# A change to a kernel

A Trainium2 kernel in Tile. Each change is traced through the code before it is run; then its result is given, and at the end why.

## The inputs

From the reference program:

~~~python
D_MODEL = 1024
BATCH = 1
SEQ = 1024
DEPTH = 2
DEC_BATCH = 8
DEC_SEQ = 1
PAST_LEN = 8192
PAGE_SIZE = 128
H_RET = 4
RET_DK = 128
RET_DV = 128
RET_W = H_RET * RET_DV
RET_CHUNK = 128
GM_GROUPS = 4
GM_CH = 128
GM_W = GM_GROUPS * GM_CH
GMLP_CHUNK = 128
MIX_W = RET_W + GM_W
IN_W = 4 * RET_W + 2 * GM_W
D_FF = 2048
CONV_W = 3
ROPE_BASE = 10000.0
EPS = 1e-6
kernel_name = "hybrid_retention_gmlp_convffn_step"
_drawn_inputs = setup_inputs
def setup_inputs(seed: int = 0) -> dict:
    key = jax.random.key(seed)
    ks = jax.random.split(key, 24)
    def nrm(k, shape, s):
        return jax.random.normal(k, shape, jnp.float32) * s
    D = D_MODEL
    return {
        "x_prompt": nrm(ks[0], (BATCH, SEQ, D), 1.0),
        "x_sample": nrm(ks[1], (DEC_BATCH, DEC_SEQ, D), 1.0),
        "state_ret": nrm(ks[2], (DEPTH, DEC_BATCH, H_RET, RET_DK, RET_DV), 0.5),
        "state_conv": nrm(ks[3], (DEPTH, DEC_BATCH, CONV_W - 1, 2 * D_FF), 1.0),
        "c_prompt": nrm(ks[4], (BATCH, D), 1.0),
        "c_sample": nrm(ks[5], (DEC_BATCH, D), 1.0),
        "w_ada": nrm(ks[6], (DEPTH, D, 6 * D), D ** -0.5),
        "b_ada": nrm(ks[7], (DEPTH, 6 * D), 0.01),
        "g_mix": 1.0 + nrm(ks[8], (DEPTH, D), 0.01),
        "w_in": nrm(ks[9], (DEPTH, D, IN_W), D ** -0.5),
        "ret_gn_gain": 1.0 + nrm(ks[10], (DEPTH, RET_W), 0.01),
        "gmlp_ln_gain": 1.0 + nrm(ks[11], (DEPTH, GM_W), 0.01),
        "w_s": nrm(ks[12], (DEPTH, GM_GROUPS, GMLP_CHUNK, GMLP_CHUNK), GMLP_CHUNK ** -0.5),
        "b_s": 1.0 + nrm(ks[13], (DEPTH, GM_GROUPS, GMLP_CHUNK), 0.1),
        "w_out": nrm(ks[14], (DEPTH, MIX_W, D), MIX_W ** -0.5),
        "g_ffn": 1.0 + nrm(ks[15], (DEPTH, D), 0.01),
        "w_up": nrm(ks[16], (DEPTH, D, 2 * D_FF), D ** -0.5),
        "conv_w": nrm(ks[17], (DEPTH, CONV_W, 2 * D_FF), CONV_W ** -0.5),
        "conv_b": nrm(ks[18], (DEPTH, 2 * D_FF), 0.01),
        "w_down": nrm(ks[19], (DEPTH, D_FF, D), D_FF ** -0.5),
        "g_final": 1.0 + nrm(ks[20], (D,), 0.01),
    }
def setup_inputs(seed=0):
    import zlib
    import numpy as np
    out = dict(_drawn_inputs(seed))
    spreads = {}
    factors = {'g_mix': 5.33,
     'ret_gn_gain': 8.0,
     'gmlp_ln_gain': 5.633,
     'g_ffn': 5.493,
     'conv_b': 7.856,
     'g_final': 5.91}
    for name, (base, spread) in spreads.items():
        noise = np.random.default_rng([zlib.crc32(name.encode()), seed]).standard_normal(out[name].shape)
        drawn = base * np.exp(spread * noise) if base else spread * noise
        out[name] = __import__('jax').numpy.asarray(drawn.astype(out[name].dtype))
    for name, factor in factors.items():
        out[name] = (out[name] * factor).astype(out[name].dtype)
    return out
~~~

## The kernel

This version passes the check below. Parts that the changes do not touch are left out, as marked.

~~~python
from contextlib import ExitStack
import concourse.bass as bass
import concourse.tile as tile
from concourse import mybir
from concourse._compat import with_exitstack
F32 = mybir.dt.float32
F32R = mybir.dt.float32r
I32 = mybir.dt.int32
ACTF = mybir.ActivationFunctionType
ALU = mybir.AluOpType
AX = mybir.AxisListType
DEPTH = 2
D = 1024
SEQ = 1024
NB = 8
T = SEQ + NB
CW = 344
NC3 = 3
KT = 8
DFF = 2048
# ... lines 21 to 31 stand in the diff
        self.ready, self.done = 0, False
class Side:
    def __init__(self):
        self.q, self.now = [], 0
    def add(self, gen, after=(), prio=1):
        t = Task(gen, tuple(after), prio)
        i = 0
        while i < len(self.q) and self.q[i].prio <= prio:
# ... lines 40 to 65 stand in the diff
    nc = tc.nc
    cp = ctx.enter_context(tc.tile_pool(name="const", bufs=1))
    lp = ctx.enter_context(tc.tile_pool(name="layer", bufs=1))
    tp = ctx.enter_context(tc.tile_pool(name="slots", bufs=NSLOT))
    sp = ctx.enter_context(tc.tile_pool(name="small", bufs=2))
    pb = ctx.enter_context(tc.tile_pool(name="pbig", bufs=2, space=bass.MemoryType.PSUM))
    pq = ctx.enter_context(tc.tile_pool(name="pside", bufs=2, space=bass.MemoryType.PSUM))
    side = Side()
    count = [0]
    def slot(name, dt=F32):
        count[0] += 1
        return tp.tile([128, SLOT], dt, tag="t", name=f"{name}_{count[0]}")
    def big():
        count[0] += 1
        return pb.tile([128, NC3, 512], F32, tag="big", name=f"big_{count[0]}")
    def sps():
        count[0] += 1
# ... lines 83 to 89 stand in the diff
    ones_m = cp.tile([128, 32], F32, name="ones_m")
    eye8 = cp.tile([8, 8], F32, name="eye8")
    eyeb = cp.tile([128, 8, 8], F32, name="eyeb")
    masks = cp.tile([128, 4, 128], F32, name="masks")
    dec = cp.tile([128, 16], F32, name="dec")
    pars = cp.tile([128, DEPTH, NPAR], F32, name="pars")
    gf = cp.tile([128, 8], F32, name="gf")
    X = cp.tile([128, KT, T], F32, name="X")
    XS = cp.tile([128, KT, NB], F32, name="XS")
    ACS = cp.tile([128, KT, NB], F32, name="ACS")
# ... lines 100 to 153 stand in the diff
        nc.tensor.matmul(out, whi, rlo, start=False, stop=False)
        nc.tensor.matmul(out, wlo, rhi, start=False, stop=stop)
    def block(ps, whi, wlo, rhi, rlo, start, stop):
        for c in range(NC3):
            s = slice(c * CW, (c + 1) * CW)
            nc.tensor.matmul(ps[:, c, 0:CW], whi, rhi[:, s], start=start, stop=False)
        for c in range(NC3):
            s = slice(c * CW, (c + 1) * CW)
            nc.tensor.matmul(ps[:, c, 0:CW], whi, rlo[:, s], start=False, stop=False)
        for c in range(NC3):
# ... lines 164 to 216 stand in the diff
            out=y.bitcast(I32), in0=x.bitcast(I32), scalar1=-0.5, scalar2=float(0x5F1FFFF9),
            op0=ALU.mult, op1=ALU.add)
        tt(out=t, in0=y, in1=y, op=ALU.mult)
        stt(out=t, in0=t, scalar=-0.703952253, in1=x, op0=ALU.mult, op1=ALU.mult)
        stt(out=y, in0=t, scalar=0.703952253 * 2.38924456, in1=y, op0=ALU.add, op1=ALU.mult)
        tt(out=t, in0=y, in1=y, op=ALU.mult)
        tt(out=t, in0=t, in1=x, op=ALU.mult)
        stt(out=t, in0=t, scalar=-10.0 / 3.0, in1=t, op0=ALU.add, op1=ALU.mult)
# ... lines 225 to 239 stand in the diff
                nc.gpsimd.tensor_tensor(out=g, in0=ACS, in1=gate[:, :, 1:9], op=ALU.mult)
# ... lines 241 to 316 stand in the diff
                        out=xs, in0=ps[:, j, 0:n], scalar=gt[:, m, 0:1], in1=xs, op0=ALU.mult, op1=ALU.add)
                if c == 2:
                    sl = slice(ms[0], ms[-1] + 1)
# ... lines 320 to 325 stand in the diff
        def __init__(self, l, mod):
            self.l, self.mod, self.raw, self.i = l, mod, {}, 0
        def issue(self, upto):
            while self.i < min(upto, 48):
                t = slot("ada")
                nc.sync.dma_start(out=t[:, 0:1024], in_=w_ada[self.l, self.i // 8, self.i % 8])
                self.raw[self.i] = t
                self.i += 1
        def part(self, p, ahead):
            mod = self.mod
            ps = sps()
            for k in range(KT):
                i = p * 8 + k
                self.issue(min(i + ahead, (p + 1) * 8))
                w = self.raw.pop(i)
                for j in range(4):
                    nc.tensor.matmul(
                        ps[32 * j:32 * j + 32, 0:256], scond[:, k, :], w[:, j * 256:(j + 1) * 256],
                        start=(k == 0), stop=(k == KT - 1), tile_position=(0, 32 * j))
                yield
            t = small([128, 256], "adat")
            nc.scalar.activation(out=t, in_=ps[:, 0:256], func=ACTF.Copy)
            yield 2
            ps = sps()
            for n in range(2):
                nc.tensor.transpose(ps[:, n * 128:(n + 1) * 128], t[:, n * 128:(n + 1) * 128], ident)
            src = ps[:, 0:256].rearrange("p (n j b) -> p j n b", n=2, j=4)[:, :, :, 0:9]
            bias = pars[:, self.l, P_ADA + p * 8:P_ADA + (p + 1) * 8].rearrange("p (j n) -> p j n", n=2)
            nc.vector.tensor_tensor(
                out=mod[:, p].rearrange("p (j n) b -> p j n b", n=2), in0=src,
                in1=bias.unsqueeze(3).to_broadcast([128, 4, 2, 9]), op=ALU.add)
            if p in (1, 4):
                g0 = P_GMIX if p == 1 else P_GFFN
                gb = pars[:, self.l, g0:g0 + 8].unsqueeze(2).to_broadcast([128, 8, 9])
                nc.vector.scalar_tensor_tensor(
                    out=mod[:, p], in0=mod[:, p], scalar=1.0, in1=gb, op0=ALU.add, op1=ALU.mult)
    mods = [cp.tile([128, 6, 8, 9], F32, name=f"mod{l}") for l in range(DEPTH)]
    adas = [Ada(l, mods[l]) for l in range(DEPTH)]
    def col(l, c):
        return pars[:, l, c:c + 1]
    def halves(src, dst, evac):
        for hf in range(2):
            ps = sps()
            for q in range(4):
                t0 = (hf * 4 + q) * 128
# ... lines 371 to 373 left out
    def split_act(mix):
        hi, lo = slot("ahi", F32R), slot("alo", F32R)
# ... lines 376 to 378 left out
    class Head:
        def __init__(self, l, h, cos, sin):
            self.l, self.h, self.cos, self.sin = l, h, cos, sin
            self.tasks = []
# ... lines 383 to 404 left out
        def evacs(self):
            return [self.evac_v, self.evac_k, self.evac_q, self.evac_g]
# ... lines 407 to 422 left out
        def task_k(self):
            h = self.h
            kt = slot("kt")
            yield 4
            def ev(hf, ps):
                nc.scalar.activation(
                    out=kt[:, hf * 512:(hf + 1) * 512], in_=ps, func=ACTF.Identity, scale=dec[:, h:h + 1])
# ... lines 430 to 436 stand in the diff
            S = self.S[:, 0:1024].rearrange("p (c e) -> p c e", c=8)
            for hf in range(2):
                ps = sps()
                for q in range(4):
                    t = slice((hf * 4 + q) * 128, (hf * 4 + q + 1) * 128)
# ... lines 442 to 487 left out
        def task_q(self):
# ... lines 489 to 494 left out
            for hf in range(2):
                ps = sps()
                for q in range(4):
                    t = slice((hf * 4 + q) * 128, (hf * 4 + q + 1) * 128)
                    nc.tensor.matmul(ps[:, q * 128:(q + 1) * 128], self.k[:, t], self.q[:, t], start=True, stop=True)
                nc.vector.tensor_tensor(
                    out=at[:, hf * 512:(hf + 1) * 512].rearrange("p (c i) -> p c i", c=4),
                    in0=ps.rearrange("p (c i) -> p c i", c=4),
# ... lines 503 to 509 stand in the diff
                    c = hf * 4 + q
                    t = slice(c * 128, (c + 1) * 128)
# ... lines 512 to 524 left out
        def task_o(self):
            l, h = self.l, self.h
            mix = slot("mix")
            gain = col(l, P_GN + h)
            yield 2
            def ev(hf, ps):
                s = slice(hf * 512, (hf + 1) * 512)
                nc.vector.scalar_tensor_tensor(
                    out=mix[:, s], in0=ps, scalar=gain, in1=self.g[:, s], op0=ALU.mult, op1=ALU.mult)
            yield from halves(self.o, mix, ev)
            ps = sps()
            nc.tensor.transpose(ps[:, 0:8], self.os, ident[0:8, 0:8])
            nc.vector.scalar_tensor_tensor(
# ... lines 538 to 545 stand in the diff
            nc.scalar.activation(out=v3(self.vv), in_=ps[:, :, 0:CW], func=ACTF.Gelu_apprx_tanh)
            self.tasks.append(side.add(self.task_v()))
        def evac_u(self, ps):
            self.u = slot("u")
            nc.scalar.activation(out=v3(self.u), in_=ps[:, :, 0:CW], func=ACTF.Gelu_apprx_tanh)
            self.tasks.append(side.add(self.task_s(), after=self.tasks))
        def evacs(self):
            return [self.evac_vv, self.evac_u]
# ... lines 554 to 570 left out
        def task_v(self):
            l, g = self.l, self.g
            self.vn = slot("vn")
            yield 2
            def ev(hf, ps):
                self.layer_norm(ps, 128, 4, self.vn[:, hf * 512:(hf + 1) * 512])
# ... lines 577 to 592 stand in the diff
            mix, tmp = slot("mix"), slot("tmp")
            yield 2
            for hf in range(2):
                ps = sps()
# ... lines 597 to 609 left out
    class Ffn:
        def __init__(self, l, cbs, acol):
            self.l, self.cbs, self.acol = l, cbs, acol
            self.f, self.tasks = {}, {}
        def get(self, *ps):
            side.drain(*[self.tasks[p] for p in ps])
            return [tuple(t[:, 0:T] for t in self.f.pop(p)) for p in ps]
# ... lines 617 to 633 left out
        def evac_b(self, ps, p):
            c1, c2 = self.c1, self.conv(ps, 16 + p)
            def rest():
                yield 2
                nc.vector.tensor_tensor(out=c2[:, 0:T], in0=c2[:, 0:T], in1=c1[:, 0:T], op=ALU.mult)
                hi, lo = slot("ahi", F32R), slot("alo", F32R)
                nc.scalar.activation(out=hi[:, 0:T], in_=c2[:, 0:T], func=ACTF.Copy)
                yield 2
                nc.vector.tensor_tensor(
                    out=lo[:, 0:T], in0=c2[:, 0:T], in1=hi.bitcast(F32)[:, 0:T], op=ALU.subtract)
                self.f[p] = (hi, lo)
            self.tasks[p] = side.add(rest())
        def evacs(self, p):
# ... lines 647 to 653 stand in the diff
        nc.gpsimd.dma_start(out=dec, in_=cdec)
        nc.gpsimd.dma_start(out=eye8, in_=eye8_d)
        nc.gpsimd.dma_start(out=eyeb, in_=eyeb_d)
        nc.gpsimd.dma_start(out=gf, in_=gfin)
        nc.gpsimd.dma_start(out=XS, in_=xT[:, :, SEQ:T])
        nc.vector.memset(ones_m, RS / D)
        nc.scalar.activation(out=scond, in_=craw, func=ACTF.Silu)
# ... lines 661 to 710 stand in the diff
            if l == 0:
                for p in range(2, 6):
                    ada_t[p] = side.add(adas[0].part(p, 3), after=list(ada_t.values())[-1:], prio=2)
# ... lines 714 to 749 stand in the diff
                if p == 0:
                    joint(ffn.evacs(0), norms)
                    if l + 1 < DEPTH:
                        for q in range(6):
# ... lines 754 to 770 stand in the diff
    import concourse.bacc as _bacc
    import concourse.tile as _tile
    from concourse import mybir as _mybir
    from concourse.bass_utils import run_bass_kernel_spmd as _run
    a = {k: np.asarray(v) for k, v in inputs.items()}
    f32 = np.float32
    L = DEPTH
    def feat(x):
        return np.moveaxis(x.reshape(x.shape[:-1] + (-1, 128)), -1, -2)
    x_all = np.concatenate([a["x_prompt"][0], a["x_sample"][:, 0]], 0)
    xT = x_all.T.reshape(8, 128, T).transpose(1, 0, 2)
    c_all = np.concatenate([a["c_prompt"], a["c_sample"], np.zeros((23, D), f32)], 0)
    cT = c_all.T.reshape(8, 128, 32).transpose(1, 0, 2)
# ... lines 784 to 792 stand in the diff
    wsT = a["w_s"].transpose(0, 3, 1, 2)
    par = np.concatenate([
        feat(a["g_mix"]), feat(a["g_ffn"]), feat(a["ret_gn_gain"]), feat(a["gmlp_ln_gain"]),
# ... lines 796 to 802 stand in the diff
    rope = np.stack([np.concatenate([cos, cos], 0), np.concatenate([-sin, sin], 0)])
    i = np.arange(128, dtype=np.float64)
    g = np.array(GAMMA, np.float64)
# ... lines 806 to 808 left out
    cdec = np.concatenate([s * g[None, :] ** (127.0 - i[:, None]), qd, RS * qd * qd, np.zeros((128, 4))], 1)
    ident = np.eye(128)
# ... lines 811 to 825 stand in the diff
    for name, v in ins.items():
        v = np.ascontiguousarray(v)
        arrays[f"in_{name}"] = v
        args.append(nc.dram_tensor(f"in_{name}", v.shape, _mybir.dt.from_np(v.dtype), kind="ExternalInput").ap())
    for name, shape in outs.items():
        args.append(nc.dram_tensor(f"out_{name}", shape, F32, kind="ExternalOutput").ap())
# ... lines 832 to 838 left out
    return (
        np.ascontiguousarray(y[None, :SEQ]),
        np.ascontiguousarray(y[SEQ:, None]),
        np.ascontiguousarray(o["rp"][:, None]),
# ... lines 843 to 847 stand in the diff
~~~

## The check

Each version is built for the chip and then run in the instruction-level simulator with its race detector on. The run must end, and the outputs must be finite and agree with the reference within bounds. A version can fail by a data race, a semaphore race, a deadlock, NaN or inf, wrong values, a read of memory that it has not written, or a refusal by the build. The simulator fills memory that was never written with NaN and refuses most reads of bytes that still belong to an earlier tile. Tile gives a tile its slot at its first write; tiles of one tag take their slots in the order in which the code first writes them, while other ready work may be reordered; a deadlock over slots is found when the kernel is built.

## Change 1, to the kernel above

~~~diff
--- before.py
+++ after.py
@@ -21,11 +21,18 @@
 EPS = 1e-6
 PAST = 8192
 SLOT = T + 2
-NSLOT = 20
+NSLOT = 21
 QW = CW // 4
 RS = 64.0 / 9.0
 GAMMA = [1.0 - 2.0 ** (-5.0 - h) for h in range(4)]
 P_GMIX, P_GFFN, P_GN, P_LN, P_CW, P_CB, P_ADA, P_W00, P_B0, NPAR = 0, 8, 16, 20, 24, 120, 152, 200, 204, 208
+OUT_GROUPS = ((0, 1, 4), (5, 2), (3, 6, 7))
+DOWN_GROUPS = ((0, 1), (2, 3), (4, 5), (6, 7), (8, 9), (10, 11, 12), (13, 14, 15))
+DOWN_AFTER = {2: 0, 4: 1, 6: 2, 8: 3, 10: 4, 15: 5}
+GROUPS3 = ((0, 1, 2), (3, 4, 5), (6, 7))
+POOL_LO = (0, 2, 3, 5, 6)
+RAW = 2
+KB = 1.31
 class Task:
     def __init__(self, gen, after, prio):
         self.gen, self.after, self.prio = gen, after, prio
@@ -40,26 +47,23 @@
             i += 1
         self.q.insert(i, t)
         return t
-    def tick(self, n=1):
-        for _ in range(n):
-            self.now += 1
-            for t in self.q:
-                if t.ready <= self.now and all(a.done for a in t.after):
-                    self._step(t)
-                    break
-    def _step(self, t):
-        try:
-            t.ready = self.now + (next(t.gen) or 1)
-        except StopIteration:
-            t.done = True
-            self.q.remove(t)
+    def tick(self, us):
+        self.now += us
+        for t in self.q:
+            if t.ready <= self.now and all(a.done for a in t.after):
+                try:
+                    t.ready = self.now + (next(t.gen) or 1.0)
+                except StopIteration:
+                    t.done = True
+                    self.q.remove(t)
+                break
     def drain(self, *tasks):
         while not all(t.done for t in tasks):
-            self.tick()
+            self.tick(0.5)
 @with_exitstack
 def tile_hybrid_decoder_step(
     ctx: ExitStack, tc: tile.TileContext,
-    xT, cT, w_in, w_out, w_up, w_down, w_ada, s_ret, s_conv, wsT, bs, lng, par, gfin,
+    xT, cT, w_in, w_out, w_up, w_down, w_ada, s_ret, s_conv, wsT, bs, par, gfin,
     rope, cmask, cdec, ident_d, eye8_d, eyeb_d,
     yT, acol_o, ncs0_o, rp_o, rs_o, vr_o,
 ):
@@ -83,7 +87,7 @@
         return pq.tile([128, 512], F32, tag="side", name=f"side_{count[0]}")
     def small(shape, name, bufs=2):
         count[0] += 1
-        return sp.tile(shape, F32, tag=name, name=f"{name}_{count[0]}", bufs=bufs)
+        return sp.tile(shape, F32, tag=name, name=f"{name}_{count[0]}", bufs=3 if name == "tok" else bufs)
     def v3(t, off=0):
         return t[:, off:off + T].rearrange("p (c n) -> p c n", c=NC3)
     ident = cp.tile([128, 128], F32, name="ident")
@@ -100,54 +104,82 @@
     Hh = cp.tile([128, KT, T], F32R, name="Hh")
     Hl = cp.tile([128, KT, T], F32R, name="Hl")
     Hhf = Hh.bitcast(F32)
+    vrows = cp.tile([128, DEPTH, 4, NB], F32, name="vrows")
     craw = slot("craw")[:, 0:256].rearrange("p (k b) -> p k b", k=KT)
     scond = cp.tile([128, KT, 32], F32, name="scond")
-    pieces = []
+    pieces, units = [], []
     for l in range(DEPTH):
-        def wi(m):
-            pieces.append(w_in[l, m])
-        def wo(k):
-            pieces.extend([w_out[l, k, 0], w_out[l, k, 1]])
+        def add(*aps):
+            pieces.extend(aps)
+            units.append(len(aps))
         def head(h):
-            for m in (8 + h, 4 + h, h, 12 + h):
-                wi(m)
+            return [w_in[l, m] for m in (8 + h, 4 + h, h, 12 + h)]
         def group(g):
-            wi(20 + g)
-            wi(16 + g)
-        head(0), head(1), group(0), wo(0), group(1), head(2), wo(2), head(3), group(2), group(3), wo(1), wo(3)
+            return [w_in[l, 20 + g], w_in[l, 16 + g]]
+        def rows(w, groups):
+            o = 0
+            for g in groups:
+                yield [w[l, o + i] for i in range(len(g))]
+                o += len(g)
+        out, down = list(rows(w_out, OUT_GROUPS)), list(rows(w_down, DOWN_GROUPS))
+        h0 = head(0)
+        add(*h0[0:2])
+        for p in h0[2:] + head(1) + group(0) + group(1):
+            add(p)
+        add(*out[0])
+        for p in head(2) + head(3) + group(2) + group(3):
+            add(p)
+        add(*out[1])
+        add(*out[2])
         for p in range(16):
-            pieces.extend([w_up[l, p], w_up[l, 16 + p]])
-            if p >= 2 and p % 2 == 0 and p < 14:
-                pieces.extend([w_down[l, p // 2 - 1, 0], w_down[l, p // 2 - 1, 1]])
-        pieces.extend([w_down[l, 6, 0], w_down[l, 6, 1], w_down[l, 7, 0], w_down[l, 7, 1]])
+            if p == 0:
+                add(w_up[l, 0], w_up[l, 16])
+            else:
+                add(w_up[l, p])
+                add(w_up[l, 16 + p])
+            if p in DOWN_AFTER:
+                add(*down[DOWN_AFTER[p]])
+        add(*down[-1])
     class Weights:
         def __init__(self):
-            self.raw, self.split, self.n = {}, {}, 0
-            self.issued = self.done = 0
+            self.raw, self.split = {}, {}
+            self.issued = self.done = self.n = self.unit = 0
         def issue(self, upto):
             while self.issued < min(upto, len(pieces)):
                 t = slot("raw")
                 nc.sync.dma_start(out=t[:, 0:1024], in_=pieces[self.issued])
                 self.raw[self.issued] = t
                 self.issued += 1
-        def prepare(self, upto):
-            while self.done < min(upto, len(pieces)):
-                self.issue(self.done + 1)
-                r = self.raw.pop(self.done)
-                hi, lo = slot("whi", F32R), slot("wlo", F32R)
-                nc.scalar.activation(out=hi[:, 0:1024], in_=r[:, 0:1024], func=ACTF.Copy)
-                nc.vector.tensor_tensor(
-                    out=lo[:, 0:1024], in0=r[:, 0:1024], in1=hi.bitcast(F32)[:, 0:1024], op=ALU.subtract)
-                self.split[self.done] = (hi, lo)
-                self.done += 1
-        def get(self):
-            self.prepare(self.n + 1)
-            w = self.split.pop(self.n)
-            self.n += 1
-            self.issue(self.n + 3)
-            return w
-        def ahead(self, n=1):
-            self.prepare(self.n + n)
+        def prepare(self):
+            i = self.done
+            self.issue(i + 1)
+            r = self.raw.pop(i)
+            hi, lo = slot("whi", F32R), slot("wlo", F32R)
+            nc.scalar.activation(out=hi[:, 0:1024], in_=r[:, 0:1024], func=ACTF.Copy)
+            nc.vector.tensor_tensor(
+                out=lo[:, 0:1024], in0=r[:, 0:1024], in1=hi.bitcast(F32)[:, 0:1024], op=ALU.subtract)
+            self.split[i] = (hi, lo)
+            self.done += 1
+            self.issue(self.done + RAW)
+        def ahead(self, keep=0):
+            if self.unit < len(units) and self.done < self.n + units[self.unit] - keep:
+                self.prepare()
+        def get(self, lazy=0):
+            k = units[self.unit]
+            while self.done < self.n + k - lazy:
+                self.prepare()
+            r = range(self.n, self.n + k)
+            self.n += k
+            self.unit += 1
+            return r
+        def __getitem__(self, i):
+            while self.done <= i:
+                self.prepare()
+            return self.split[i]
+        def tile(self, unit, t):
+            hi, lo = self[unit[t // 8]]
+            c = (t % 8) * 128
+            return hi[:, c:c + 128], lo[:, c:c + 128]
     W = Weights()
     def mm3(out, whi, wlo, rhi, rlo, start, stop):
         nc.tensor.matmul(out, whi, rhi, start=start, stop=False)
@@ -164,53 +196,54 @@
             s = slice(c * CW, (c + 1) * CW)
             nc.tensor.matmul(ps[:, c, 0:CW], wlo, rhi[:, s], start=False, stop=stop)
     def unit(evac):
-        hi, lo = W.get()
+        u = W.get()
         ps = big()
         for k in range(KT):
-            ks = slice(k * 128, (k + 1) * 128)
-            block(ps, hi[:, ks], lo[:, ks], Hh[:, k], Hl[:, k], k == 0, k == KT - 1)
-            if k == 4:
+            hi, lo = W.tile(u, k)
+            block(ps, hi, lo, Hh[:, k], Hl[:, k], k == 0, k == KT - 1)
+            if k in (2, 4, 6):
                 W.ahead()
             if k < KT - 1:
-                side.tick()
+                side.tick(KB)
         evac(ps)
-        side.tick()
+        side.tick(KB)
     def joint(evacs, norms):
-        ws = [W.get(), W.get()]
+        u = W.get()
         pss = [big(), big()]
         for c in range(NC3):
             side.drain(norms[c])
             s = slice(c * CW, (c + 1) * CW)
-            for (hi, lo), ps in zip(ws, pss):
+            for i, ps in enumerate(pss):
                 for k in range(KT):
-                    ks = slice(k * 128, (k + 1) * 128)
-                    mm3(ps[:, c, 0:CW], hi[:, ks], lo[:, ks], Hh[:, k, s], Hl[:, k, s], k == 0, k == KT - 1)
-                    side.tick()
+                    hi, lo = W.tile(u, i * 8 + k)
+                    mm3(ps[:, c, 0:CW], hi, lo, Hh[:, k, s], Hl[:, k, s], k == 0, k == KT - 1)
+                    side.tick(KB / 3)
             if c == 1:
                 W.ahead()
         for e, ps in zip(evacs, pss):
             e(ps)
     def partial(acts, gt, first):
-        for half in range(2):
-            hi, lo = W.get()
-            for j in range(4):
-                m = half * 4 + j
-                ps = big()
-                for k, (ah, al) in enumerate(acts):
-                    ks = slice(k * 512 + j * 128, k * 512 + (j + 1) * 128)
-                    block(ps, hi[:, ks], lo[:, ks], ah, al, k == 0, k == len(acts) - 1)
-                    if k == 0:
-                        side.tick()
-                nc.vector.scalar_tensor_tensor(
-                    out=v3(X[:, m]), in0=ps[:, :, 0:CW], scalar=gt[:, m, 0:1], in1=v3(X[:, m]),
-                    op0=ALU.mult, op1=ALU.add)
-                if j == 2:
-                    W.ahead()
-                if first:
-                    nc.vector.tensor_copy(ACS[:, m], ps[:, 2, CW - NB:CW])
-                else:
-                    nc.vector.tensor_tensor(out=ACS[:, m], in0=ps[:, 2, CW - NB:CW], in1=ACS[:, m], op=ALU.add)
-                side.tick()
+        u = W.get(lazy=1)
+        K = len(acts)
+        for m in range(KT):
+            ps = big()
+            for k, (ah, al) in enumerate(acts):
+                hi, lo = W.tile(u, m * K + k)
+                block(ps, hi, lo, ah, al, k == 0, k == K - 1)
+                if k < K - 1:
+                    side.tick(KB)
+            nc.vector.scalar_tensor_tensor(
+                out=v3(X[:, m]), in0=ps[:, :, 0:CW], scalar=gt[:, m, 0:1], in1=v3(X[:, m]),
+                op0=ALU.mult, op1=ALU.add)
+            if first:
+                nc.vector.tensor_copy(ACS[:, m], ps[:, 2, CW - NB:CW])
+            else:
+                nc.vector.tensor_tensor(out=ACS[:, m], in0=ps[:, 2, CW - NB:CW], in1=ACS[:, m], op=ALU.add)
+            if m < 2 and W.done < u[-1] + 1:
+                W.prepare()
+            elif m >= 3:
+                W.ahead()
+            side.tick(KB)
     def rsqrt(x, y, t):
         tt, stt = nc.vector.tensor_tensor, nc.vector.scalar_tensor_tensor
         nc.vector.tensor_scalar(
@@ -225,15 +258,18 @@
         stt(out=y, in0=t, scalar=5.0, in1=y, op0=ALU.add, op1=ALU.mult)
     def squares(c, ms, hold):
         n = CW if c < 2 else CW - NB
-        t = slot("sq")
+        t = v3(slot("sq"))
         nc.scalar.activation(
-            out=v3(t)[:, 0:len(ms), 0:n], in_=X[:, ms[0]:ms[-1] + 1, c * CW:c * CW + n], func=ACTF.Square)
+            out=t[:, 0:len(ms), 0:n], in_=X[:, ms[0]:ms[-1] + 1, c * CW:c * CW + n], func=ACTF.Square)
         hold.append(t)
-    def norm(c, hold, A, B, gate=None, out=None):
+        if len(hold) == 2:
+            a, b = hold
+            nc.gpsimd.tensor_tensor(out=a[:, :, 0:n], in0=a[:, :, 0:n], in1=b[:, :, 0:n], op=ALU.add)
+    def inv_rms(c, hold, gate=None):
         n = CW if c < 2 else CW - NB
-        s = slice(c * CW, c * CW + n)
-        a, b, d = [v3(t) for t in hold]
+        a, _, d = hold
         tt = nc.vector.tensor_tensor
+        tt(out=d[:, 0:2, 0:n], in0=a[:, 0:2, 0:n], in1=d[:, 0:2, 0:n], op=ALU.add)
         if c == 2:
             if gate is not None:
                 g = small([128, KT, NB], "gs")
@@ -241,76 +277,91 @@
                 nc.gpsimd.tensor_tensor(out=XS, in0=XS, in1=g, op=ALU.add)
             q = small([128, KT, NB], "gs")
             nc.scalar.activation(out=q, in_=XS, func=ACTF.Square)
+        tt(out=d[:, 0, 0:n], in0=d[:, 0, 0:n], in1=d[:, 1, 0:n], op=ALU.add)
+        if c == 2:
             nc.vector.tensor_reduce(
-                out=a[:, 0, n:CW], in_=q.rearrange("p m b -> p b m"), axis=AX.X, op=ALU.add)
-        tt(out=a[:, :, 0:n], in0=a[:, :, 0:n], in1=b[:, :, 0:n], op=ALU.add)
-        tt(out=a[:, 0:2, 0:n], in0=a[:, 0:2, 0:n], in1=d[:, 0:2, 0:n], op=ALU.add)
-        tt(out=a[:, 1, 0:n], in0=a[:, 1, 0:n], in1=a[:, 2, 0:n], op=ALU.add)
-        tt(out=a[:, 0, 0:n], in0=a[:, 0, 0:n], in1=a[:, 1, 0:n], op=ALU.add)
-        yield
+                out=a[:, 2, n:CW], in_=q.rearrange("p m b -> p b m"), axis=AX.X, op=ALU.add)
+        tt(out=a[:, 2, 0:n], in0=d[:, 0, 0:n], in1=a[:, 2, 0:n], op=ALU.add)
+        yield 2.0
         ps = sps()
         for j in range(4):
             nc.tensor.matmul(
-                ps[32 * j:32 * j + 32, 0:QW], ones_m, a[:, 0, j * QW:(j + 1) * QW], start=True, stop=True,
+                ps[32 * j:32 * j + 32, 0:QW], ones_m, a[:, 2, j * QW:(j + 1) * QW], start=True, stop=True,
                 tile_position=(0, 32 * j))
         w = small([128, 3, QW], "rw")
         nc.vector.tensor_scalar(
             out=w[:, 0], in0=ps[:, 0:QW], scalar1=EPS * RS, scalar2=None, op0=ALU.add)
         rsqrt(w[:, 0], w[:, 1], w[:, 2])
-        yield
-        ps = sps()
+        yield 3.0
+        r = sps()
         for j in range(4):
             nc.tensor.matmul(
-                ps[:, j * QW:(j + 1) * QW], ident[:, 32 * j:32 * j + 1].to_broadcast([128, 128]), w[:, 1],
+                r[:, j * QW:(j + 1) * QW], ident[:, 32 * j:32 * j + 1].to_broadcast([128, 128]), w[:, 1],
                 start=True, stop=True)
-        r = small([128, CW], "rt")
-        nc.scalar.activation(out=r, in_=ps[:, 0:CW], func=ACTF.Copy)
-        yield
-        for m0 in (0, 3, 6):
+        return r
+    def samples(r, A, B, out=None):
+        q = small([128, KT, NB], "gs")
+        ss = slice(SEQ, T)
+        rb = r[:, CW - NB:CW].unsqueeze(1).to_broadcast([128, KT, NB])
+        nc.vector.tensor_tensor(out=q, in0=XS, in1=rb, op=ALU.mult)
+        if out is None:
+            yield
+            nc.gpsimd.tensor_tensor(out=q, in0=q, in1=A[:, :, 1:9], op=ALU.mult)
+            nc.gpsimd.tensor_tensor(out=q, in0=q, in1=B[:, :, 1:9], op=ALU.add)
+            nc.scalar.activation(out=Hh[:, :, ss], in_=q, func=ACTF.Copy)
+            nc.gpsimd.tensor_tensor(out=Hl[:, :, ss], in0=q, in1=Hhf[:, :, ss], op=ALU.subtract)
+        else:
+            nc.gpsimd.tensor_tensor(out=q, in0=q, in1=A.to_broadcast([128, KT, NB]), op=ALU.mult)
+            nc.sync.dma_start(out=out[:, :, ss], in_=q)
+    def norm(c, hold, A, B, gate=None, out=None):
+        n = CW if c < 2 else CW - NB
+        s = slice(c * CW, c * CW + n)
+        r = yield from inv_rms(c, hold, gate)
+        yield 1.0
+        late = []
+        for ms in GROUPS3:
             t = v3(slot("nt"))
-            ms = range(m0, min(m0 + 3, KT))
-            for m in ms:
-                tm = t[:, m - m0, 0:n]
+            for j, m in enumerate(ms):
                 nc.vector.scalar_tensor_tensor(
-                    out=tm, in0=X[:, m, s], scalar=A[:, m, 0:1], in1=r[:, 0:n], op0=ALU.mult, op1=ALU.mult)
-                if out is None:
-                    nc.scalar.activation(out=Hh[:, m, s], in_=tm, func=ACTF.Identity, bias=B[:, m, 0:1])
-                    nc.vector.scalar_tensor_tensor(
-                        out=Hl[:, m, s], in0=tm, scalar=B[:, m, 0:1], in1=Hhf[:, m, s],
-                        op0=ALU.add, op1=ALU.subtract)
-                    yield
+                    out=t[:, j, 0:n], in0=X[:, m, s], scalar=A[:, m, 0:1], in1=r[:, 0:n],
+                    op0=ALU.mult, op1=ALU.mult)
             if out is not None:
-                nc.sync.dma_start(out=out[:, m0:m0 + len(ms), s], in_=t[:, 0:len(ms), 0:n])
-                yield
-        if c == 2:
-            q = small([128, KT, NB], "gs")
-            ss = slice(SEQ, T)
-            rb = r[:, n:CW].unsqueeze(1).to_broadcast([128, KT, NB])
-            nc.gpsimd.tensor_tensor(out=q, in0=XS, in1=rb, op=ALU.mult)
-            if out is None:
-                nc.gpsimd.tensor_tensor(out=q, in0=q, in1=A[:, :, 1:9], op=ALU.mult)
-                nc.gpsimd.tensor_tensor(out=q, in0=q, in1=B[:, :, 1:9], op=ALU.add)
-                nc.scalar.activation(out=Hh[:, :, ss], in_=q, func=ACTF.Copy)
-                tt(out=Hl[:, :, ss], in0=q, in1=Hhf[:, :, ss], op=ALU.subtract)
+                nc.sync.dma_start(out=out[:, ms[0]:ms[-1] + 1, s], in_=t[:, 0:len(ms), 0:n])
             else:
-                nc.gpsimd.tensor_tensor(out=q, in0=q, in1=A.to_broadcast([128, KT, NB]), op=ALU.mult)
-                nc.sync.dma_start(out=out[:, :, ss], in_=q)
-    def final_partial(acts, gt, first, A, B, out=None):
-        ws = [W.get() for _ in range(len(acts))]
+                for f in late:
+                    f()
+                late = []
+                for j, m in enumerate(ms):
+                    tm, b = t[:, j, 0:n], B[:, m, 0:1]
+                    if m in POOL_LO:
+                        nc.scalar.activation(out=tm, in_=tm, func=ACTF.Identity, bias=b)
+                        nc.scalar.activation(out=Hh[:, m, s], in_=tm, func=ACTF.Copy)
+                        nc.gpsimd.tensor_tensor(out=Hl[:, m, s], in0=tm, in1=Hhf[:, m, s], op=ALU.subtract)
+                    else:
+                        nc.scalar.activation(out=Hh[:, m, s], in_=tm, func=ACTF.Identity, bias=b)
+                        late.append(lambda tm=tm, b=b, m=m: nc.vector.scalar_tensor_tensor(
+                            out=Hl[:, m, s], in0=tm, scalar=b, in1=Hhf[:, m, s], op0=ALU.add, op1=ALU.subtract))
+            if ms[0] == 0 and c == 2:
+                yield from samples(r, A, B, out)
+            yield 1.0
+        for f in late:
+            f()
+    def final_partial(acts, gt, A, B, out=None):
+        u = W.get(lazy=1)
+        K = len(acts)
         norms = []
         for c in range(NC3):
             n = CW if c < 2 else CW - NB
             s = slice(c * CW, (c + 1) * CW)
             hold = []
-            for ms in ((0, 1, 2), (3, 4, 5), (6, 7)):
+            for ms in GROUPS3:
                 ps = big()
                 for j, m in enumerate(ms):
                     for k, (ah, al) in enumerate(acts):
-                        hi, lo = ws[(k // 2) * 2 + m // 4]
-                        k0 = (k % 2) * 512 + (m % 4) * 128
-                        mm3(ps[:, j, 0:CW], hi[:, k0:k0 + 128], lo[:, k0:k0 + 128], ah[:, s], al[:, s],
-                            k == 0, k == len(acts) - 1)
-                    side.tick(2)
+                        hi, lo = W.tile(u, m * K + k)
+                        mm3(ps[:, j, 0:CW], hi, lo, ah[:, s], al[:, s], k == 0, k == K - 1)
+                    if j < len(ms) - 1:
+                        side.tick(K * KB / 3)
                 for j, m in enumerate(ms):
                     xs = X[:, m, c * CW:c * CW + n]
                     nc.vector.scalar_tensor_tensor(
@@ -320,6 +371,11 @@
                     nc.vector.tensor_tensor(
                         out=ACS[:, sl], in0=ps[:, 0:len(ms), n:CW], in1=ACS[:, sl], op=ALU.add)
                 squares(c, ms, hold)
+                if c == 0 and ms[0] == 0:
+                    W[u[-1]]
+                if c >= 1 and out is None:
+                    W.ahead()
+                side.tick(K * KB / 3)
             norms.append(side.add(norm(c, hold, A, B, gate=gt if c == 2 else None, out=out), prio=0))
         return norms
     class Ada:
@@ -430,7 +486,7 @@
             yield from halves(self.k, kt, ev)
             ps = sps()
             nc.tensor.transpose(ps[0:8, 0:128], self.k[:, SEQ:T], ident)
-            ks = small([8, 128], "ks")
+            ks = small([8, 128], "tok")
             nc.scalar.activation(out=ks, in_=ps[0:8, 0:128], func=ACTF.Copy, scale=128.0 ** -0.5)
             yield
             self.S = slot("S")
@@ -503,7 +559,7 @@
                     in1=masks[:, h].unsqueeze(1).to_broadcast([128, 4, 128]), op=ALU.mult)
                 yield
             yield
-            self.o, self.os = slot("o"), small([8, 128], "os")
+            self.o, self.os = slot("o"), small([8, 128], "tok")
             for hf in range(2):
                 ps = sps()
                 for q in range(4):
@@ -538,8 +594,8 @@
                 out=mix[:, SEQ:T], in0=ps[:, 0:8], scalar=gain, in1=self.g[:, SEQ:T], op0=ALU.mult, op1=ALU.mult)
             self.mix = split_act(mix)
     class Group:
-        def __init__(self, l, g, wst, bsb, lnr):
-            self.l, self.g, self.wst, self.bsb, self.lnr = l, g, wst, bsb, lnr
+        def __init__(self, l, g, wst, bsb):
+            self.l, self.g, self.wst, self.bsb = l, g, wst, bsb
             self.tasks = []
         def evac_vv(self, ps):
             self.vv = slot("vv")
@@ -577,16 +633,16 @@
             yield from halves(self.vv, self.vn, ev)
             ps = sps()
             nc.tensor.transpose(ps[0:8, 0:128], self.vv[:, SEQ:T], ident)
-            vr = small([8, 128], "vr")
+            vr = small([8, 128], "tok")
             self.layer_norm(ps, 8, 1, vr)
-            nc.vector.tensor_tensor(out=vr, in0=vr, in1=self.lnr[:, g * 128:(g + 1) * 128], op=ALU.mult)
-            nc.gpsimd.dma_start(out=vr_o[l, :, g * 128:(g + 1) * 128], in_=vr)
             yield 3
             ps = sps()
             nc.tensor.transpose(ps[:, 0:8], vr, ident[0:8, 0:8])
             self.ss = small([128, 8], "ss")
+            vo = vrows[:, l, g]
+            nc.vector.tensor_scalar(out=vo, in0=ps[:, 0:8], scalar1=col(l, P_LN + g), scalar2=None, op0=ALU.mult)
             nc.vector.tensor_scalar(
-                out=self.ss, in0=ps[:, 0:8], scalar1=col(l, P_W00 + g), scalar2=col(l, P_B0 + g),
+                out=self.ss, in0=vo, scalar1=col(l, P_W00 + g), scalar2=col(l, P_B0 + g),
                 op0=ALU.mult, op1=ALU.add)
         def task_s(self):
             l, g = self.l, self.g
@@ -647,7 +703,6 @@
             return [lambda ps: self.evac_a(ps, p), lambda ps: self.evac_b(ps, p)]
     with tc.manual_schedule():
         nc.sync.dma_start(out=craw, in_=cT)
-        adas[0].issue(4)
         nc.gpsimd.dma_start(out=ident, in_=ident_d)
         nc.gpsimd.dma_start(out=pars, in_=par.rearrange("l p n -> p l n"))
         nc.gpsimd.dma_start(out=masks, in_=cmask)
@@ -661,50 +716,73 @@
         def load_x(c):
             s = slice(c * CW, (c + 1) * CW)
             nc.sync.dma_start(out=X[:, :, s], in_=xT[:, :, s])
-        load_x(0)
-        t0 = side.add(adas[0].part(0, 6))
-        t1 = side.add(adas[0].part(1, 6))
+        for c in range(NC3):
+            load_x(c)
+        A, B = mods[0][:, 1], mods[0][:, 0]
+        tn = [slot("tn") for _ in range(KT)]
+        ts_ = small([128, KT, NB], "ts")
+        def prenorm(c):
+            n = CW if c < 2 else CW - NB
+            s = slice(c * CW, c * CW + n)
+            hold = []
+            for ms in GROUPS3:
+                squares(c, ms, hold)
+            yield 0.1
+            r = yield from inv_rms(c, hold)
+            for m in range(KT):
+                nc.vector.tensor_tensor(out=tn[m][:, s], in0=X[:, m, s], in1=r[:, 0:n], op=ALU.mult)
+            if c == 2:
+                rb = r[:, n:CW].unsqueeze(1).to_broadcast([128, KT, NB])
+                nc.vector.tensor_tensor(out=ts_, in0=XS, in1=rb, op=ALU.mult)
+        def modulate(c):
+            n = CW if c < 2 else CW - NB
+            s = slice(c * CW, c * CW + n)
+            for ms in GROUPS3:
+                for m in ms:
+                    tm, sc, sh = tn[m][:, s], A[:, m, 0:1], B[:, m, 0:1]
+                    nc.scalar.activation(out=Hh[:, m, s], in_=tm, func=ACTF.Identity, scale=sc, bias=sh)
+                    nc.vector.tensor_scalar(
+                        out=tm, in0=tm, scalar1=sc, scalar2=sh, op0=ALU.mult, op1=ALU.add)
+                for m in ms:
+                    nc.vector.tensor_tensor(
+                        out=Hl[:, m, s], in0=tn[m][:, s], in1=Hhf[:, m, s], op=ALU.subtract)
+                yield 1.0
+            if c == 2:
+                ss = slice(SEQ, T)
+                nc.gpsimd.tensor_tensor(out=ts_, in0=ts_, in1=A[:, :, 1:9], op=ALU.mult)
+                nc.gpsimd.tensor_tensor(out=ts_, in0=ts_, in1=B[:, :, 1:9], op=ALU.add)
+                nc.scalar.activation(out=Hh[:, :, ss], in_=ts_, func=ACTF.Copy)
+                nc.vector.tensor_tensor(out=Hl[:, :, ss], in0=ts_, in1=Hhf[:, :, ss], op=ALU.subtract)
+        t1 = side.add(adas[0].part(1, 5))
+        t0 = side.add(adas[0].part(0, 5), after=[t1])
+        pre = [side.add(prenorm(c), prio=0) for c in range(NC3)]
+        side.drain(t1, *pre)
+        W.ahead()
+        W.ahead()
         side.drain(t0)
-        load_x(1)
-        hold = {c: [] for c in range(NC3)}
-        groups = ((0, 1, 2), (3, 4, 5), (6, 7))
-        for ms in groups:
-            squares(0, ms, hold[0])
-        side.drain(t1)
-        load_x(2)
-        A, B = mods[0][:, 1], mods[0][:, 0]
-        norms = [side.add(norm(0, hold[0], A, B), prio=0)]
-        side.drain(norms[0])
-        for c in (1, 2):
-            def later(c=c):
-                for ms in groups:
-                    squares(c, ms, hold[c])
-                yield
-                yield from norm(c, hold[c], mods[0][:, 1], mods[0][:, 0])
-            norms.append(side.add(later(), prio=0))
+        norms = [side.add(modulate(c), prio=0) for c in range(NC3)]
         for l in range(DEPTH):
             mod = mods[l]
             gt1, gt2 = mod[:, 2], mod[:, 5]
             cos, sin = slot("cos"), slot("sin")
             nc.gpsimd.dma_start(out=cos[:, 0:T], in_=rope[0])
             nc.gpsimd.dma_start(out=sin[:, 0:T], in_=rope[1])
-            wst = lp.tile([128, 4, 128], F32, tag="wst", name=f"wst{l}")
-            bsb = lp.tile([128, 4, 128], F32, tag="bsb", name=f"bsb{l}")
-            lnr = lp.tile([8, 512], F32, tag="lnr", name=f"lnr{l}")
+            wst = lp.tile([128, 4, 128], F32, tag="la", name=f"wst{l}")
+            bsb = lp.tile([128, 4, 128], F32, tag="lb", name=f"bsb{l}")
             nc.gpsimd.dma_start(out=wst, in_=wsT[l])
             nc.gpsimd.dma_start(out=bsb, in_=bs[l].partition_broadcast(128))
-            nc.gpsimd.dma_start(out=lnr, in_=lng[l].partition_broadcast(8))
             nc.gpsimd.affine_select(
                 out=wst, in_=wst, pattern=[[0, 4], [1, 128]], channel_multiplier=-1, base=0,
                 compare_op=ALU.is_ge, fill=0.0)
             heads = [Head(l, h, cos, sin) for h in range(4)]
-            grps = [Group(l, g, wst, bsb, lnr) for g in range(4)]
+            grps = [Group(l, g, wst, bsb) for g in range(4)]
             def run_units(ev):
                 for e in ev:
                     unit(e)
-            def mixes(*objs):
+            def mixes(ks):
+                objs = [(heads + grps)[k] for k in ks]
                 side.drain(*[o.tasks[-1] for o in objs])
-                return [o.mix for o in objs]
+                return [tuple(t[:, 0:T] for t in o.mix) for o in objs]
             ev = heads[0].evacs()
             joint(ev[:2], norms)
             ada_t = {}
@@ -714,36 +792,31 @@
             run_units(ev[2:])
             run_units(heads[1].evacs())
             run_units(grps[0].evacs())
-            a = mixes(heads[0], heads[1])
+            run_units(grps[1].evacs())
             if l == 0:
                 side.drain(ada_t[2])
-            partial([(x[0][:, 0:T], x[1][:, 0:T]) for x in a], gt1, True)
-            run_units(grps[1].evacs())
-            run_units(heads[2].evacs())
-            a = mixes(grps[0], grps[1])
-            partial([(x[0][:, 0:T], x[1][:, 0:T]) for x in a], gt1, False)
-            run_units(heads[3].evacs())
-            run_units(grps[2].evacs())
-            run_units(grps[3].evacs())
-            a = mixes(heads[2], heads[3])
-            partial([(x[0][:, 0:T], x[1][:, 0:T]) for x in a], gt1, False)
-            a = mixes(grps[2], grps[3])
+            partial(mixes(OUT_GROUPS[0]), gt1, True)
+            for h in (2, 3):
+                run_units(heads[h].evacs())
+            for g in (2, 3):
+                run_units(grps[g].evacs())
+            partial(mixes(OUT_GROUPS[1]), gt1, False)
+            a = mixes(OUT_GROUPS[2])
             if l == 0:
                 side.drain(*ada_t.values())
             sc = slot("sconv")
             scv = sc[:, 0:512].rearrange("p (r i b) -> p r i b", r=2, b=8)
             nc.gpsimd.dma_start(out=scv, in_=s_conv[l])
             nc.gpsimd.dma_start(out=ncs0_o[l], in_=s_conv[l, :, 1])
-            cbs = lp.tile([128, 32, 8], F32, tag="cbs", name=f"cbs{l}")
-            acol = lp.tile([128, 32, 10], F32, tag="acol", name=f"acol{l}")
+            cbs = lp.tile([128, 32, 8], F32, tag="la", name=f"cbs{l}")
+            acol = lp.tile([128, 32, 10], F32, tag="lb", name=f"acol{l}")
             def bc(c0):
                 return pars[:, l, c0:c0 + 32].unsqueeze(2).to_broadcast([128, 32, 8])
             nc.gpsimd.tensor_tensor(out=cbs, in0=scv[:, 0], in1=bc(P_CW), op=ALU.mult)
             nc.gpsimd.tensor_tensor(out=scv[:, 1], in0=scv[:, 1], in1=bc(P_CW + 32), op=ALU.mult)
             nc.gpsimd.tensor_tensor(out=cbs, in0=cbs, in1=scv[:, 1], op=ALU.add)
             nc.gpsimd.tensor_tensor(out=cbs, in0=cbs, in1=bc(P_CB), op=ALU.add)
-            norms = final_partial(
-                [(x[0][:, 0:T], x[1][:, 0:T]) for x in a], gt1, False, mod[:, 4], mod[:, 3])
+            norms = final_partial(a, gt1, mod[:, 4], mod[:, 3])
             ffn = Ffn(l, cbs, acol)
             nxt = None
             for p in range(16):
@@ -754,17 +827,17 @@
                             nxt = side.add(adas[l + 1].part(q, 3), after=[nxt] if nxt else [], prio=2)
                 else:
                     run_units(ffn.evacs(p))
-                if p >= 2 and p % 2 == 0 and p < 14:
-                    partial(ffn.get(p - 2, p - 1), gt2, p == 2)
+                if p in DOWN_AFTER:
+                    partial(ffn.get(*DOWN_GROUPS[DOWN_AFTER[p]]), gt2, p == 2)
             if nxt:
                 side.drain(nxt)
             nc.gpsimd.dma_start(out=acol_o[l], in_=acol)
-            partial(ffn.get(12, 13), gt2, False)
-            fs = ffn.get(14, 15)
+            fs = ffn.get(*DOWN_GROUPS[-1])
             if l + 1 < DEPTH:
-                norms = final_partial(fs, gt2, False, mods[l + 1][:, 1], mods[l + 1][:, 0])
+                norms = final_partial(fs, gt2, mods[l + 1][:, 1], mods[l + 1][:, 0])
             else:
-                norms = final_partial(fs, gt2, False, gf.unsqueeze(2), None, out=yT)
+                norms = final_partial(fs, gt2, gf.unsqueeze(2), None, out=yT)
+        nc.gpsimd.dma_start(out=vr_o, in_=vrows)
         side.drain(*norms)
 def kernel(**inputs):
     import numpy as np
@@ -784,9 +857,10 @@
     def cols(w):
         m = w.shape[2] // 128
         return w.reshape(L, 8, 128, m, 128).transpose(0, 3, 2, 1, 4).reshape(L, m, 128, 1024)
-    def rows(w):
-        g = w.shape[1] // 256
-        return w.reshape(L, g, 2, 128, 2, 512).transpose(0, 1, 4, 3, 2, 5).reshape(L, g, 2, 128, 1024)
+    def rows(w, groups):
+        t = w.reshape(L, -1, 128, 8, 128)
+        o = np.concatenate([t[:, list(g)].transpose(0, 3, 1, 2, 4).reshape(L, -1, 128, 128) for g in groups], 1)
+        return o.reshape(L, -1, 8, 128, 128).transpose(0, 1, 3, 2, 4).reshape(L, -1, 128, 1024)
     w_ada = a["w_ada"].reshape(L, 8, 128, 6, 1024).transpose(0, 3, 1, 2, 4)
     s_ret = a["state_ret"].transpose(0, 2, 3, 1, 4)
     s_conv = a["state_conv"].reshape(L, NB, 2, 32, 128).transpose(0, 4, 2, 3, 1)
@@ -796,7 +870,8 @@
         feat(a["conv_w"]).transpose(0, 2, 1, 3).reshape(L, 128, 96), feat(a["conv_b"]), feat(a["b_ada"]),
         np.repeat(a["w_s"][:, None, :, 0, 0], 128, 1), np.repeat(a["b_s"][:, None, :, 0], 128, 1),
     ], 2)
-    freq = np.exp(f32(-np.log(10000.0)) * np.arange(64, dtype=f32) / f32(64)).astype(f32)
+    arg = (f32(-np.log(10000.0)) * np.arange(64, dtype=f32) / f32(64)).astype(f32)
+    freq = np.exp(arg.astype(np.float64)).astype(f32)
     pos = np.concatenate([np.arange(SEQ), np.full(NB, PAST)]).astype(f32)
     ang = (pos[None, :] * freq[:, None]).astype(f32)
     cos, sin = np.cos(ang.astype(np.float64)).astype(f32), np.sin(ang.astype(np.float64)).astype(f32)
@@ -811,15 +886,15 @@
     eye8 = np.eye(8)
     eyeb = np.tile(np.eye(8)[None], (128, 1, 1))
     ins = {
-        "xT": xT, "cT": cT, "w_in": cols(a["w_in"]), "w_out": rows(a["w_out"]), "w_up": cols(a["w_up"]),
-        "w_down": rows(a["w_down"]), "w_ada": w_ada, "s_ret": s_ret, "s_conv": s_conv, "wsT": wsT,
-        "bs": a["b_s"], "lng": a["gmlp_ln_gain"], "par": par, "gfin": feat(a["g_final"]),
+        "xT": xT, "cT": cT, "w_in": cols(a["w_in"]), "w_out": rows(a["w_out"], OUT_GROUPS), "w_up": cols(a["w_up"]),
+        "w_down": rows(a["w_down"], DOWN_GROUPS), "w_ada": w_ada, "s_ret": s_ret, "s_conv": s_conv, "wsT": wsT,
+        "bs": a["b_s"], "par": par, "gfin": feat(a["g_final"]),
         "rope": rope.astype(f32), "cmask": cmask.astype(f32), "cdec": cdec.astype(f32), "ident": ident.astype(f32),
         "eye8": eye8.astype(f32), "eyeb": eyeb.astype(f32),
     }
     outs = {
         "yT": (128, 8, T), "acol": (L, 128, 32, 10), "ncs0": (L, 128, 32, NB), "rp": (L, 4, 128, 128),
-        "rs": (L, 4, 128, NB, 128), "vr": (L, NB, 512),
+        "rs": (L, 4, 128, NB, 128), "vr": (128, L, 4, NB),
     }
     nc = _bacc.Bacc("TRN2", target_bir_lowering=False, num_devices=1)
     arrays, args = {}, []
@@ -843,5 +918,5 @@
         np.ascontiguousarray(ac[:, None, 0:2]),
         np.ascontiguousarray(o["rs"].transpose(0, 3, 1, 2, 4)),
         np.ascontiguousarray(np.stack([b1, ac[:, 2:10]], 2)),
-        np.ascontiguousarray(o["vr"][:, :, None]),
+        np.ascontiguousarray(o["vr"].transpose(1, 3, 2, 0).reshape(L, NB, 1, 512)),
     )
~~~

### Trace

1. Hunks in order.
- Constants: `NSLOT` 20→21, plus group tables, `POOL_LO`, `RAW`, `KB`.
- `Side.tick` takes a time in µs and runs one step.
- The `lng` argument is gone. Tag "tok" has three buffers. `vrows` is new in SBUF.
- `pieces` gains `units`. `Weights` has lazy preparation, indexing and `tile`.
- `unit`, `joint` and `partial` index pieces through `W.tile`.
- `squares` adds the first two tiles on GpSimd. `inv_rms`, `samples` and `norm` keep `r` in PSUM, tag "side".
- `final_partial` takes K acts and prepares weights ahead.
- `ks`, `os`, `vr` share "tok". `vr` output goes through `vrows`.
- The prologue has `prenorm`/`modulate` with eight `tn` slots.
- wst/cbs share "la" and bsb/acol share "lb".
- The mixer and FFN orders change. Host `rows`, `freq` and `vr` layout change.

2. Host packing. `t[:, list(g)].transpose(0, 3, 1, 2, 4)` gives order (m, k), so block t = m*K+k. The kernel asks for `W.tile(u, m * K + k)` and takes piece t//8, column (t%8)*128. For K=3 there are 24 blocks, three pieces; for K=2, two pieces. w_out: 3+2+3 = 8. w_down: five of 2 and two of 3 = 16. `units.append(len(aps))` agrees. `heads + grps` indexed by (0,1,4), (5,2), (3,6,7) matches the row blocks, heads first.

3. Unit order against use. The list has head0 v,k as one unit, its two others, head1, group0, group1, out[0], head2, head3, group2, group3, out[1], out[2]. The layer loop runs exactly that. For p=15 the down group 5 follows both w_up pieces, then `down[-1]`. The orders agree.

4. Sum of squares. For ms (6,7) only rows 0 and 1 of d are written. `d[:, 0:2]` becomes a[0:2]+d[0:2], then d0+d1, then `a[:, 2, 0:n] = d0 + a2`. All eight squares enter once. For c=2 the reduce writes a[:,2,336:344]. The matmuls read a[:,2] in four slices of 86, ending at 344. No unwritten byte is read.

5. Is `r` in PSUM legal for its readers? The readers are `nc.vector` operations with one PSUM input (`in1=r`, `in1=rb`), the other being X or XS in SBUF. The GpSimd lines in `samples` touch only q, A, B, Hh and Hl. The Trainium skill (PSUM page) forbids GpSimd there and allows VectorE one PSUM tensor input; both hold. The four matmuls in `r` cover disjoint columns 0-343 of one bank, each started and stopped alone with nothing accumulated later, so clearing bits does no harm.

6. PSUM slots, tag "side", two. Ada's `ps` stays live across its k yields. In the prologue `prenorm` consumes its `ps` and `r` inside one step each, so one transient plus Ada's makes two. In `final_partial` a norm holds `r` across yields, while the next norm may take `ps` and later `r`: two. Is an Ada part live as a third? `side.drain(*ada_t.values())` precedes the first use and `side.drain(nxt)` the second. New Ada parts are added only after `joint`, which drains all norms. Closed.

7. `modulate`: tm = tn*A+B on Vector is written after ScalarE reads tn for Hh; same tile, ordered by Tile. Hl = tm-Hh. Its fp32 rounding differs slightly from ScalarE's, but the low part absorbs it. `modulate` needs mods p=1 and p=0; t1 and t0 are drained first. `ts_` is written by prenorm(2), before use.

8. `norm` late lambdas bind tm, b, m as defaults; n, s, c belong to the generator. Channels 1, 4, 7 are flushed in the next group, or after the loop, so all of Hl is written before a drain of the norm ends.

9. "la"/"lb", one buffer. `cbs` is written after mixes of all three groups, which drain groups 0-3, so wst and bsb have no later reader. `acol_o` is issued before layer 1 writes bsb. "tok": ks, os and vr are short-lived; os0, os1 and one vr make three. The exact lifetime of ks is in lines left out.

10. `vrows`: each (l, g) is written in task_v, and the DMA comes after both layers. It equals the normalized value times gain, and ss uses vo*W00+B0 as before. Host transpose (1,3,2,0) gives L, NB, 4, 128.

11. Space. X, Hh, Hl 99072; 21*4136 = 86856; const about 9984; layer 4096 (was 8448); small about 6736 (rt's 2752 gone). Sum 206744, against about 212,800; the old sum on the same terms is 210480. The unseen small tiles fitted in the old, larger total.

12. Slots in the FFN tail. After p=10, nothing drains until p=15: f10..f14 = 10. In the last w_up unit, current 2 + three prepared pieces 6 + raw 2 + c1 = 21, exactly `NSLOT`. In `partial` for (10,11,12): f 12, at m=4 current 4, next0 2, raw 2 = 20, and whi, wlo make 22. The wlo waits for piece 1, whose last reader is t=15, the m=5 matmul. That matmul needs only evacuations already coded earlier, so PE can reach it; no cycle.

13. Slots in `final_partial`, chunk 1: acts 6, weights 6, next unit 4, raw 2 = 18. Add a and d of chunk 1, and nt0 (tick 7): 21. At tick 8, nt1 needs a 22nd. nt0 is released only by its late Vector operation for m=1, coded after nt1's first writes. Cycle? It would be one, with Vector issue fixed to code order by `tc.manual_schedule()`, if no other slot of tag "t" came free. The late operation does not depend on nt1 and uses no new slot, but Vector reaches it only after nt1's writes; PE can run on into chunk 2, where the matmuls for m=0 to 2 are the last readers of the first weight piece, so its two slots are freed for nt1 and nt2. Then a2 brings 16+a1+d1+a2 = 19, and norm1's first steps free d1 and a1 before more is needed.

14. Mixer peak at the first `partial`: acts 6, cos/sin 2, weights and raws 8, group1 about 4, Ada up to 3 could pass 21, but the task states depend on lines left out.

15. Weighing. Values, operands, PSUM slots and space all close. The riskiest place is step 13, closed only by PE's chunk 2 matmuls freeing a weight piece; a slot deadlock found by the build is the main alternative. The forecast is a pass, with moderate confidence.

Verdict before the run: it passes the check (chance of passing: 66 in 100).

### Result

The version deadlocked.

~~~text
DeadlockException: Deadlock detected!
Tile side_41_225 (needed by I-226, InstMatmult from kernel.py::298) is waiting for a slot of tag 'side' of pool 'pside' (bufs=2); all of that tag's slots are held by side_25_179, side_39_210.
Tile rw_40_215 (needed by I-216, InstTensorScalarPtr from kernel.py::292) is waiting for a slot of tag 'rw' of pool 'small' (bufs=2); all of that tag's slots are held by rw_21_148, rw_24_169.
If the tiles on a line above must be live at the same time, raise bufs= for their tag or give some of them another tag.
  line 907, in kernel: with _tile.TileContext(nc) as tc:
~~~

## Trying a fix

Two tags block each other. Counting names through the prologue: `prenorm(0)` takes side_20 and rw_21, `prenorm(1)` takes side_23 and rw_24, Ada part 1 takes side_25, and `prenorm(2)` takes side_39 and rw_40. Each `w` lives until the `r` matmuls, one `yield 3.0` later. At 5.5 `prenorm(2)` opens its `w` before `prenorm(0)` resumes at 6.0. So rw_40 waits for rw_21, whose readers write side_41. That tile waits for side_39, which is read only by the write of rw_40; side_25 stays with Ada through its k steps. The line `pre = [side.add(prenorm(c), prio=0) for c in range(NC3)]` set this off, as step 6 counted no "rw" tile. To keep the overlap, the repair holds three w tiles. A third "rw" buffer breaks the cycle and keeps the overlap; chaining the tasks would remove it.

~~~diff
--- before.py
+++ after.py
@@ -289,5 +289,5 @@
                 ps[32 * j:32 * j + 32, 0:QW], ones_m, a[:, 2, j * QW:(j + 1) * QW], start=True, stop=True,
                 tile_position=(0, 32 * j))
-        w = small([128, 3, QW], "rw")
+        w = small([128, 3, QW], "rw", bufs=3)
         nc.vector.tensor_scalar(
             out=w[:, 0], in0=ps[:, 0:QW], scalar1=EPS * RS, scalar2=None, op0=ALU.add)
~~~

With three buffers rw_40 is written at once, side_39 is released, and side_41 follows while Ada keeps side_25. Only three prenorm tasks exist, so three suffice. The buffer adds 3 * 86 * 4 = 1032 bytes, 1056 with padding, taking step 11's total to 207800 of about 212,800. In "t", raws and `tn` reach 13 + 8 = 21, which fits. The slot order of step 13 and the left-out mixer lines may still hide a second deadlock, so confidence is moderate. Chance of passing: 62 in 100.

The patched version passed the check.

The run confirms that a third "rw" buffer clears both waits and that no second slot deadlock, in "t" or elsewhere, was hidden. It was the simulator's check, not a run on a chip. The patch cures the fault: the three `prenorm` tasks still overlap, with no order added. It gives up 1056 bytes per partition. As `inv_rms` also serves `norm`, those tasks draw on the same three buffers. The try's 21 for "t" is not the prologue's peak. At the second `W.ahead()`, eight Ada raws, eight `tn`, one split pair, two weight raws and the new pair make 22. The `wlo` there waits until a matmul of Ada part 0, coded later but ready, frees a raw.

## Why change 1 failed

The deciding rule comes from the check's description: first writes of a tag follow code order. Within tag "side", side_41, the `r` of `prenorm(0)`, therefore cannot take a slot ahead of side_39, the `ps` that `prenorm(2)` opens in an earlier coded step. A reader that waits for its own output slot keeps its input's slot too.

The old kernel drained both Ada parts and the first norm before it added the other two norms. Two norms need no more than the two "rw" buffers that it had, and no Ada accumulation held a "side" tile beside them.

On a chip. The build stops while the instructions are being ordered, so no program exists and nothing reaches a chip.

The trace in hindsight. Step 6 went wrong: "`prenorm` consumes its `ps` and `r` inside one step each, so one transient plus Ada's makes two." It took a consumer coded in the same step for one that can run. The consumer of `ps` writes a tile that needs a slot of its own, and no step counted tag "rw".

The printed `small(..., bufs=2)`, the yields, the 0.5 tick in `drain` and the missing `after=` in `pre` were enough to see it, by running the three `prenorm` tasks and the first Ada part by hand.

Step 13 left the wait for a slot of tag "t" resting on PE running on into chunk 2. The patched version keeps those lines and passed. Step 15 repeated the error of step 6 in stating that the PSUM slots close. It named a slot deadlock as the alternative but pointed to step 13, and so to the wrong tag.

To carry over. When a change to a cooperative scheduler lengthens yields or adds tasks side by side, simulate the ticks and write the first writes of every tag in order, counting together each tag whose tile lives across a yield (here "side" and "rw" among others). A tile's slot counts as free only if its reader can itself get its output slot.
